# A change to a kernel

A Trainium2 kernel in raw Bass. Each change is traced through the code before it is run; then its result is given, and at the end why.

## The inputs

From the reference program:

~~~python
D_MODEL = 1024
BATCH = 1
SEQ = 512
DEPTH = 1
MEM_LEN = 256
MLA_HEADS = 8
MLA_Q_RANK = 384
MLA_KV_RANK = 128
MLA_NOPE = 64
MLA_ROPE = 32
MLA_V = 64
Q_BLOCK = 128
RET_HEADS = 4
RET_DK = 64
RET_DV = 128
RET_CHUNK = 128
X_HEADS = 4
X_DH = 128
N_BRANCH = 3
PEER_HEADS = 8
PEER_N_KEYS = 128
PEER_N_EXPERTS = PEER_N_KEYS * PEER_N_KEYS
PEER_TOPK = 16
PEER_DQ = 256
PEER_DHALF = PEER_DQ // 2
PEER_TOKEN_BLOCK = 128
ROPE_BASE = 10000.0
EPS = 1e-6
IN_SPLITS = (MLA_Q_RANK, MLA_KV_RANK, MLA_ROPE,
             RET_HEADS * RET_DK, RET_HEADS * RET_DK, RET_HEADS * RET_DV, RET_HEADS * RET_DV,
             X_HEADS * X_DH, N_BRANCH * D_MODEL)
IN_COLS = sum(IN_SPLITS)
kernel_name = "hybrid_mla_retention_memxattn_peer"
~~~

The reference program's inputs, by name, type and shape:

~~~text
x: float32 [1, 512, 1024]
mem: float32 [1, 256, 1024]
positions: int32 [1, 512]
attn_norm_g: float32 [1, 1024]
w_in: float32 [1, 1024, 5664]
mla_q_norm_g: float32 [1, 384]
w_uq: float32 [1, 384, 768]
mla_kv_norm_g: float32 [1, 128]
w_ukv: float32 [1, 128, 1024]
mla_qn_g: float32 [1, 96]
mla_kn_g: float32 [1, 96]
w_o_mla: float32 [1, 512, 1024]
ret_gn_g: float32 [1, 4, 128]
w_o_ret: float32 [1, 512, 1024]
mem_norm_g: float32 [1, 1024]
w_mem_kv: float32 [1, 1024, 1024]
x_qn_g: float32 [1, 128]
x_kn_g: float32 [1, 128]
w_o_cross: float32 [1, 512, 1024]
w_out: float32 [1, 1024, 1024]
ffn_norm_g: float32 [1, 1024]
peer_w_q: float32 [1, 1024, 2048]
peer_keys: float32 [1, 8, 2, 128, 128]
peer_u: float32 [1, 16384, 1024]
peer_v: float32 [1, 16384, 1024]
~~~

## The kernel

This version passes the check below. Parts that the changes do not touch are left out, as marked.

~~~python
from contextlib import ExitStack
import numpy as np
import concourse.bass as bass
from concourse import mybir
F32 = mybir.dt.float32
I32 = mybir.dt.int32
U32 = mybir.dt.uint32
ALU = mybir.AluOpType
ACT = mybir.ActivationFunctionType
AX = mybir.AxisListType
P = 128
D = 1024
S = 512
M = 256
T = S // P
KD = D // P
HA, NOPE, ROPE, VD = 8, 64, 32, 64
QK = NOPE + ROPE
QR, KVR = 384, 128
HR, RK, RV = 4, 64, 128
HX, XD = 4, 128
HP, NK, TOP = 8, 128, 16
EPS = 1e-6
SPLITS = (QR, KVR, ROPE, HR * RK, HR * RK, HR * RV, HR * RV, HX * XD, 3 * D)
OFF = [sum(SPLITS[:i]) for i in range(len(SPLITS))]
(C_Q, C_KV, C_KR, R_Q, R_K, R_V, R_G, X_Q, GATES) = OFF
COLS = sum(SPLITS)
CHUNKS = 12
CW = COLS // CHUNKS
EARLY = 6
LATE = ((CHUNKS - 2, 1), (CHUNKS - 2, 2), (CHUNKS - 2, 3), (CHUNKS - 1, 1), (CHUNKS - 1, 2), (CHUNKS - 1, 3))
UNITS = [(c, t) for c in range(EARLY, CHUNKS) for t in range(T) if (c, t) not in LATE] + list(LATE)
FIRST_LATE = len(UNITS) - len(LATE)
SLOT = KD * 512
NEG = -1e30
ATT_SCALE = QK ** -0.5
MEM_SCALE = XD ** -0.5
RING = 4
GAIN_LOADS, CONSTANT_LOADS = 5, 7
TWO_PI = 6.283185307179586
# ... lines 41 to 43 left out
PI_LOW = 3.1415925
ROUND = 12582912.0
GELU_A, GELU_B = 0.7978845608028654, 0.044715
K_ID = 0
K_DECAY = K_ID + P
K_XI = K_DECAY + HR * P
K_ZETA = K_XI + HR * P
K_IOTA = K_ZETA + HR
K_INV = K_IOTA + TOP
K_END = K_INV + 48
FRONT_USES = ([("cT", 4), ("xqT", 5), ("q0", 2), ("q1", 3), ("kv0", 2), ("kv1", 3),
# ... lines 55 to 62 left out
SETUP_USES = {2: EARLY, 3: EARLY, 4: EARLY, 5: EARLY, 6: 4, 7: 4}
BANK, ORDER, PER_BANK = {}, {}, {b: 0 for b in SETUP_USES}
# ... lines 65 to 67 left out
EVENTS = {"c_stats": 6, "c_rstd": 1, "c_normed": 6, "r_roped": 1, "kz": 1, "rg_tanh": 1,
          "qk_roped": 1, "ro_stats": 4, "ro_done": 1, "p_exp": HA, "gate_tanh": 3, "merged": 1, "mem_max": 2,
          "f_stats": 1, "f_rstd": 1, "xn_scaled": 1, "xn_done": 1, "best_sub": 1, "best_exp": 1, "handed": 1, "handed_rest": 1}
LAST_PRODUCT = ["kv1", "y0b", "y1b", "y2b", "ha", "hb", "pq0", "pq1", "pq2", "pq3"]
CHUNKS_PER_TILE = len(LAST_PRODUCT)
KEPT = HP - 2
DVE_LINKS = 150
PEER_LINKS = HP * 3
STEPS = (["stats", "latent_rstd", "latent_scale", "turn_latents", "turn_ret", "q_proj", "kv_proj", "ret_scores",
# ... lines 77 to 81 left out
         + ["top3", "choice3", "place3"])
STEP = {name: i for i, name in enumerate(STEPS)}
QUANTUM = 2
QUANTA = (HP - 1) * TOP // QUANTUM
WEIGHTS = [1.8 if i >= STEP["query1"] else 1.0 for i in range(len(STEPS))]
PLACE = [sum(WEIGHTS[:i]) / (sum(WEIGHTS) + 1) for i in range(len(STEPS))]
UNITS_AFTER = {"stats": 2, "latent_rstd": 1, "latent_scale": 1, "kv_proj": 1, "ret_scores": 1, "qk_stats": 1,
               "ret_out": 1, "qk_norm": 1, "qk_rope": 1, **{f"att{i}": 1 for i in range(HA - 1)}, "att_out": 1,
               "score3": 2, "top3": 4}
assert sum(UNITS_AFTER.values()) == len(UNITS)
def build(nc, a, out):
    with ExitStack() as ctx:
        def sb(name, shape, dt=F32):
            return ctx.enter_context(nc.sbuf_tensor(name, shape, dt))
        def sem(name):
            return ctx.enter_context(nc.semaphore(name))
        wring = sb("wring", [P, 2, SLOT])
        ub = sb("ub", [P, RING, D])
        vb = sb("vb", [P, RING, D])
        pa = sb("pa", [P, GATES])
# ... lines 102 to 109 left out
        work = sb("work", [P, 4096])
# ... lines 111 to 141 left out
        ps = [ctx.enter_context(nc.psum_tensor(f"bank{b}", [P, 512], F32)) for b in range(8)]
        proj = nc.dram_tensor("proj_scratch", (S, COLS), F32, kind="Internal").ap()
# ... lines 144 to 152 left out
        scores = work[:, 0:2048].rearrange("p (h n) -> p h n", n=NK)
        cand = work[:, 2048:4096].rearrange("p (h n) -> p h n", n=TOP * TOP)
        hot = work[:, 0:2048].rearrange("p (h k j) -> p h k j", k=TOP, j=TOP)
        kTh = kT[:, :].rearrange("p (h s) -> p h s", s=S)
        memT = kT[:, 0:KD * M].rearrange("p (k m) -> p k m", m=M)
        memN = kT[:, KD * M:KD * M + 2 * D].rearrange("p (m d) -> p m d", d=D)
        xT = ub[:, :, :].rearrange("p r d -> p (r d)").rearrange("p (k s) -> p k s", s=S)
        stage = vb[:, :, :].rearrange("p r d -> p (r d)")[:, 0:2 * T * CW].rearrange("p (b t n) -> p b t n", b=2, t=T)
        pqT, cT, res = ssb, oT, merged
        rqT, rkT = mT[0:RK, 0:HR, :], mT[0:RK, HR:2 * HR, :]
        inner = merged[:, 0:HR * P].rearrange("p (h n) -> p h n", n=P)
        rxT = merged[0:RK, HR * P:2 * HR * P].rearrange("p (h n) -> p h n", n=P)
        rstd_x, rstd_m, c_st, qk_st = small[:, 0:4], small[:, 4:6], small[:, 8:14], small[:, 16:32]
        ro_st, f_st, mem_st, l_att = small[:, 32:36], small[:, 36:37], small[:, 40:42], small[:, 48:56]
# ... lines 167 to 174 left out
        w_in = [sem("weights_in_0"), sem("weights_in_1")]
        full = {b: sem(f"psum_full_{b}") for b in SETUP_USES}
        drained = {b: sem(f"psum_drained_{b}") for b in SETUP_USES}
        ev = {n: sem("ev_" + n) for n in EVENTS}
        s_parked = [sem("stage_parked_0"), sem("stage_parked_1")]
        s_pa, s_gt, s_h, s_mask = sem("projection_in"), sem("gates_in"), sem("residual_in"), sem("mask_in")
        s_sums, s_rope = sem("setup_sums"), sem("setup_rope")
        s_rstd, s_angles, s_mem_g, s_mem_keys = sem("setup_rstd"), sem("setup_angles"), sem("setup_mem_gain"), sem("memory_keys")
        s_x_g, s_ready = sem("setup_x_gain"), sem("setup_ready")
        units_done, unit_drained = sem("gate_units_done"), [sem("gate_unit_drained_0"), sem("gate_unit_drained_1")]
        dve_chain, act_chain = sem("dve_chain"), sem("act_chain")
        peer_chain = sem("peer_chain")
        u_in = [sem(f"u_in_{r}") for r in range(RING)]
        v_in = [sem(f"v_in_{r}") for r in range(RING)]
        dots, gelu_in, gelu_tanh = sem("dots_done"), sem("gelu_in"), sem("gelu_tanh")
        s_wts, s_diag, v_used = sem("weights_ready"), sem("diag_ready"), sem("v_used")
        s_taken, s_out = sem("sum_taken"), sem("out_stored")
        FULL = {name: full[b] for name, b in BANK.items()}
        DRAINED = {name: drained[b] for name, b in BANK.items()}
        def bank_free(name, t):
            return DRAINED[name], SETUP_USES[BANK[name]] + t * PER_BANK[BANK[name]] + ORDER[name]
        def computed(name, t):
            return FULL[name], SETUP_USES[BANK[name]] + t * PER_BANK[BANK[name]] + ORDER[name] + 1
        def in_sbuf(name, t):
            return DRAINED[name], SETUP_USES[BANK[name]] + t * PER_BANK[BANK[name]] + ORDER[name] + 1
        def event(name, t, k=None):
            return ev[name], t * EVENTS[name] + (EVENTS[name] if k is None else k)
        def key_tiles(t):
            return 1 if isinstance(t, int) else T
        def units_before(c):
            return sum(1 for chunk, _ in UNITS[:FIRST_LATE] if chunk < c)
        block = ctx.enter_context(nc.Block())
        @block.sync
        def _(sp):
            def w_in_chunk(i, b):
                if isinstance(i, int):
                    sp.wait_ge(full[7], 2 * b + 1)
                else:
                    sp.wait_ge(full[5], 2 * i + b - 1)
                    sp.nop(nofuse=True)
                sp.dma_start(wring[:, b, 0:KD * CW].rearrange("p (k n) -> p k n", n=CW),
                             a["w_in"][2 * i + b] if isinstance(i, int) else
                             a["w_in"][bass.ds(2 * i + b, 1), :, :, :].rearrange("o p k n -> p (o k) n"))\
                    .then_inc(w_in[b], 16)
            def gate_chunk(c, late=False):
                if late:
                    sp.wait_ge(*computed(("pq2", "pq3")[c % 2], 0))
                elif c == EARLY:
                    sp.wait_ge(full[5], EARLY)
                elif c == EARLY + 1:
                    sp.wait_ge(*computed("kv1", 0))
                else:
                    sp.wait_ge(units_done, units_before(c - 1))
                b = c % 2 if late else (c + 1) % 2
                sp.dma_start(wring[:, b, 0:KD * CW].rearrange("p (k n) -> p k n", n=CW), a["w_in"][c])\
                    .then_inc(w_in[b], 16)
            def park(i, b):
                for t in range(T):
                    sp.wait_ge(drained[2 + t], 2 * i + b + 1)
                sp.nop(nofuse=True)
                sp.dma_start(proj[:, bass.ds((2 * i + b) * CW, CW)].rearrange("(t p) n -> p t n", p=P),
                             stage[:, b, :, :]).then_inc(s_parked[b], 16)
            def park_gates(c, late=False):
                n = len(UNITS) if late and c == CHUNKS - 1 else FIRST_LATE + len(LATE) // 2 if late else units_before(c + 1)
                sp.wait_ge(unit_drained[0], (n + 1) // 2)
                sp.wait_ge(unit_drained[1], n // 2)
                t0, t1 = (1, T) if late else (0, 1) if (c, 1) in LATE else (0, T)
                sp.dma_start(proj[t0 * P:t1 * P, c * CW:(c + 1) * CW].rearrange("(t p) n -> p t n", p=P),
                             stage[:, c % 2, t0:t1, :]).then_inc(s_parked[c % 2], 16)
            for k, (name, n) in enumerate((("attn_norm_g", KD), ("mem_norm_g", KD), ("mla_q_norm_g", 3),
                                           ("mla_kv_norm_g", 1), ("x_qn_g", 1))):
                at = (0, KD, 2 * KD, 2 * KD + 3, 2 * KD + 4)[k]
                sp.dma_start(gcols[:, at:at + n], a[name]).then_inc(s_gains, 16)
            sp.dma_start(memT, a["memT"].rearrange("(k p) m -> p k m", p=P)).then_inc(s_memT, 16)
            for b in range(2):
                sp.dma_start(wring[:, b, :].rearrange("p (k n) -> p k n", n=512),
                             a["w_mem_kv"].rearrange("o (k p) n -> p (o k) n", p=P)[:, :, b * 512:b * 512 + 512])\
                    .then_inc(w_in[b], 16)
                if b:
                    continue
# ... lines 255 to 257 left out
                for dst, name in ((grow[:, :], "ffn_norm_g"), (gnrow[:, :], "ret_gn_g"), (qkrow[:, 0, :], "mla_qn_g"),
                                  (qkrow[:, 1, :], "mla_kn_g"), (mkrow[:, :], "x_kn_g")):
                    src = a[name]
                    if name == "ret_gn_g":
                        src = src.rearrange("o h d -> o (h d)")
                    sp.dma_start(dst, src.broadcast_to((P, src.shape[1]))).then_inc(s_const, 16)
            sp.dma_start(hx[:, :, :], a["x"].rearrange("o (t p) d -> p (o t) d", p=P)).then_inc(s_x, 16)
            sp.dma_start(xT, a["xT"].rearrange("(k p) s -> p k s", p=P)).then_inc(s_xT, 16)
            w_in_chunk(0, 0)
            sp.dma_start(keysT[:, :, :], a["keysT"]).then_inc(s_keys, 16)
# ... lines 268 to 272 left out
            def chunk_sources():
                for name in ("w_o_mla", "w_o_ret", "w_o_cross"):
                    yield a[name].rearrange("o (k p) n -> p (o k) n", p=P), 1024, 4
                w_out = a["w_out"].rearrange("o (k p) n -> p (o k) n", p=P)
                for c in range(2):
                    yield w_out[:, :, c * 512:c * 512 + 512], 512, 8
                w_q = a["peer_w_q"].rearrange("o (k p) n -> p (o k) n", p=P)
                for c in range(4):
                    yield w_q[:, :, c * 512:c * 512 + 512], 512, 8
            def weights(t, c):
                b = c % 2
                if c >= 2:
                    sp.wait_ge(*computed(LAST_PRODUCT[c - 2], t))
                else:
                    sp.wait_ge(*computed(LAST_PRODUCT[c - 2], t - 1))
                sp.nop(nofuse=True)
                load_weights(c)
            def load_weights(c):
                b = c % 2
                if c == 0:
                    sp.dma_start(wring[:, b, 0:3 * HA * QK].rearrange("p (k n) -> p k n", n=HA * QK),
                                 a["w_uq"].rearrange("o (k p) n -> p (o k) n", p=P)).then_inc(w_in[b], 16)
                    sp.dma_start(wring[:, b, 2304:2304 + 1024], a["w_ukv"].rearrange("o p n -> (o p) n"))\
                        .then_inc(w_in[b], 16)
                else:
                    src, n, k = list(chunk_sources())[c - 1]
                    sp.dma_start(wring[:, b, :].rearrange("p (k n) -> p k n", n=n), src).then_inc(w_in[b], 16)
            def front(t):
                rows = bass.ds(t * P, P)
                sp.wait_ge(*event("ro_done", t - 1))
                sp.nop(nofuse=True)
                sp.dma_start(pa[:, :], proj[rows, 0:GATES]).then_inc(s_pa, 16)
                sp.wait_ge(*in_sbuf(f"s{HA - 1}", t - 1))
                sp.nop(nofuse=True)
                sp.dma_start(mask[:, :], a["mask"][rows, :]).then_inc(s_mask, 16)
                sp.wait_ge(*event("handed_rest", t - 1))
                sp.nop(nofuse=True)
                sp.dma_start(h_next, a["x"].rearrange("o s d -> (o s) d")[rows, :]).then_inc(s_h, 16)
                weights(t, 0)
                weights(t, 1)
                for br in range(3):
                    sp.wait_ge(*in_sbuf(f"y{(br - 1) % 3}b", t if br else t - 1))
                    sp.nop(nofuse=True)
                    sp.dma_start(gt[:, :], proj[rows, GATES + br * D:GATES + br * D + D]).then_inc(s_gt, 16)
                    weights(t, 2 + br)
                for c in range(5, CHUNKS_PER_TILE):
                    weights(t, c)
            def store(t):
                sp.wait_ge(s_taken, t + 2)
                sp.nop(nofuse=True)
                sp.dma_start(out.rearrange("o s d -> (o s) d")[bass.ds(t * P, P), :], res[:, :]).then_inc(s_out, 16)
                sp.wait_ge(s_out, 16 * (t + 1))
                sp.nop(nofuse=True)
            def first_front():
                sp.wait_ge(full[5], EARLY - 1)
                load_weights(0)
                park(EARLY // 2 - 1, 0)
                gate_chunk(EARLY)
                park(EARLY // 2 - 1, 1)
                sp.dma_start(mask[:, :], a["mask"][0:P, :]).then_inc(s_mask, 16)
                for b in range(2):
                    sp.wait_ge(s_parked[b], 16 * (EARLY // 2))
                sp.dma_start(pa[:, :], proj[0:P, 0:GATES]).then_inc(s_pa, 16)
                sp.wait_ge(s_ready, 1)
                sp.dma_start(h_next, a["x"][0, 0:P, :]).then_inc(s_h, 16)
                for c in range(EARLY + 1, CHUNKS):
                    gate_chunk(c)
                    park_gates(c - 1)
                sp.wait_ge(units_done, units_before(CHUNKS - 1))
                load_weights(1)
                for br in range(3):
                    for b in range(2):
                        sp.wait_ge(s_parked[b], 16 * (EARLY // 2 + br + 1))
                    if br:
                        sp.wait_ge(*in_sbuf(f"y{br - 1}b", 0))
                    sp.dma_start(gt[:, :], proj[0:P, GATES + br * D:GATES + br * D + D]).then_inc(s_gt, 16)
                    if br == 0:
                        park_gates(CHUNKS - 1)
                        sp.wait_ge(units_done, FIRST_LATE)
                        load_weights(2)
                    else:
                        weights(0, 2 + br)
                for c in range(5, CHUNKS_PER_TILE):
                    weights(0, c)
                for c in (CHUNKS - 2, CHUNKS - 1):
                    gate_chunk(c, late=True)
                for c in (CHUNKS - 2, CHUNKS - 1):
                    park_gates(c, late=True)
                for b in range(2):
                    sp.wait_ge(s_parked[b], 16 * (CHUNKS // 2 + 1))
            first_front()
            with sp.Fori(1, T) as t:
                front(t)
                store(t - 1)
            store(T - 1)
        @block.gpsimd
        def _(pool):
            def gather(dst, table, t, h, k, arrived, used):
                n = t * (HP * TOP) + h * TOP + k
                pool.wait_ge(used, n + 1)
                pool.nop(nofuse=True)
                pool.indirect_dma_start(dst[:, k % RING, :], None, table, bass.IndirectOffsetOnAxis(
                    ap=idx[:, h * TOP + k:h * TOP + k + 1], axis=0)).then_inc(arrived[k % RING], 16)
            def head(u=None, v=None):
                for k in range(TOP):
                    if u:
                        gather(ub, a["peer_u"], *u, k, u_in, dots)
                    if v:
                        gather(vb, a["peer_v"], *v, k, v_in, v_used)
            def heads(t):
                for h in range(1, HP):
                    if h == KEPT:
                        pool.wait_ge(*event("handed_rest", t))
                    head((t, h), (t, h - 1))
            pool.wait_ge(*event("handed", 0))
            pool.wait_ge(units_done, len(UNITS))
            head((0, 0))
            for b in range(2):
                pool.wait_ge(s_parked[b], 16 * (CHUNKS // 2 + 1))
            with pool.Fori(1, T) as t:
                heads(t - 1)
                pool.wait_ge(*event("handed", t))
                head((t, 0), (t - 1, HP - 1))
            heads(T - 1)
            head(v=(T - 1, HP - 1))
        @block.scalar
        def _(act):
            A = nc.scalar.activation
            def setup():
                act.wait_ge(s_memN, 16)
                for m in range(2):
                    if m:
                        act.wait_ge(s_sums, m)
                    A(merged[:, :], memN[:, m, :], ACT.Square, scale=D ** -0.5,
                      accum_out=rstd_m[:, m:m + 1]).then_inc(s_sums, 1)
                act.wait_ge(s_x, 16)
                for t in range(T):
                    act.wait_ge(s_sums, 2 + t)
                    A(merged[:, :], hx[:, t, :], ACT.Square, scale=D ** -0.5,
                      accum_out=rstd_x[:, t:t + 1]).then_inc(s_sums, 1)
                act.wait_ge(s_angles, 1)
                for i in range(2):
                    A(rope[:, :, i, :], work[:, 192 * (1 + i):192 * (2 + i)].rearrange("p (t n) -> p t n", n=48),
                      ACT.Sin).then_inc(s_rope, 1)
            def drain_projection(i):
                for b in range(2):
                    for t in (0, 2):
                        act.wait_ge(full[2 + t], 2 * i + b + 1)
                        if not isinstance(i, int):
                            act.wait_ge(s_parked[b], 16 * i)
                        A(stage[:, b, t, :], ps[2 + t][:, 0:CW], ACT.Copy, scale=rstd_x[:, t:t + 1])\
                            .then_inc(drained[2 + t], 1)
            def gate_unit(u):
                c, t = UNITS[u]
                if u % 2 and u < FIRST_LATE:
                    return
                act.wait_ge(units_done, u + 1)
                act.wait_ge(s_parked[c % 2], 16 * (c // 2 if u < FIRST_LATE else CHUNKS // 2))
                A(stage[:, c % 2, t, :], ps[u % 2][:, 0:CW], ACT.Copy, scale=rstd_x[:, t:t + 1])\
                    .then_inc(unit_drained[u % 2], 1)
            setup()
            act.wait_ge(s_rstd, 1)
            drain_projection(0)
            with act.Fori(1, EARLY // 2) as i:
                drain_projection(i)
            def gate_tanh(t, br):
                act.wait_ge(s_gt, 16 * (3 * t + br + 1))
                A(gt[:, :], gt[:, :], ACT.Tanh, scale=0.5).then_inc(ev["gate_tanh"], 1)
            def front(t):
                yield STEP["stats"]
# ... lines 443 to 445 left out
                for j, (at, n) in enumerate(parts):
                    A(tmp[:, junk[j]:junk[j] + n], pa[:, at:at + n], ACT.Square, scale=n ** -0.5,
                      accum_out=c_st[:, j:j + 1]).then_inc(ev["c_stats"], 1)
                A(rth[:, :], pa[:, R_G:R_G + 512], ACT.Tanh, scale=0.5).then_inc(ev["rg_tanh"], 1)
                yield STEP["latent_scale"]
                act.wait_ge(*event("c_rstd", t))
                for j, (at, n) in enumerate(parts):
                    A(pa[:, at:at + n], pa[:, at:at + n], ACT.Copy, scale=c_st[:, j:j + 1]).then_inc(ev["c_normed"], 1)
                yield STEP["turn_latents"]
                act.wait_ge(*computed("cT", t))
# ... lines 456 to 460 left out
                bank = ps[BANK["xqT"]]
                A(xqT[:, :, :], bank[:, :], ACT.Copy, scale=gcols[:, 2 * KD + 4:2 * KD + 5]).then_inc(DRAINED["xqT"], 1)
                yield STEP["ret_out"]
                act.wait_ge(*computed("ro", t))
# ... lines 465 to 498 left out
                act.wait_ge(*computed("roT", t))
                A(oT[:, :, :], ps[BANK["roT"]][:, :], ACT.Copy, scale=0.5).then_inc(DRAINED["roT"], 1)
                gate_tanh(t, 1)
                yield STEP["mem_probs"]
                for h in range(HX):
                    act.wait_ge(*event("mem_max", t, h // 2 + 1))
                    ins = A(ssb[:, h // 2, (h % 2) * M:(h % 2) * M + M], ps[6 + h // 2][:, (h % 2) * M:(h % 2) * M + M],
                            ACT.Exp, scale=MEM_SCALE, bias=mmax[:, h:h + 1], accum_out=l_mem[:, h:h + 1])
# ... lines 507 to 523 left out
                act.wait_ge(*in_sbuf("hb", t))
                A(tmp[:, :], h_next, ACT.Square, scale=D ** -0.5, accum_out=f_st).then_inc(ev["f_stats"], 1)
                yield STEP["xn"]
                act.wait_ge(*event("f_rstd", t))
                A(xn_next, h_next, ACT.Copy, scale=f_st).then_inc(ev["xn_scaled"], 1)
                yield STEP["turn_xn"]
                for i in range(2):
                    act.wait_ge(*computed(f"xT{i}", t))
                    nc.scalar.copy(mT[:, 4 * i:4 * i + 4, :], ps[BANK[f"xT{i}"]][:, :]).then_inc(DRAINED[f"xT{i}"], 1)
                for c in range(4):
                    yield STEP[f"query_end{c}"]
# ... lines 535 to 539 left out
                yield STEP["choice3"]
                act.wait_ge(*event("best_sub", t))
                A(besub, besub, ACT.Exp).then_inc(ev["best_exp"], 1)
            def peer_tanh(t, h):
                act.wait_ge(gelu_in, t * HP + h + 1)
                A(acts[:, 2, :], acts[:, 2, :], ACT.Tanh, scale=GELU_A).then_inc(gelu_tanh, 1)
            def peer(u, v, k0):
                for k in range(k0, k0 + QUANTUM):
                    if v:
                        t, h = v
                        n = t * (HP * TOP) + h * TOP + k
                        if k == 0:
                            act.wait_ge(s_wts, t * HP + h + 1)
                        act.wait_ge(v_used, n + 1)
                        A(diag[:, k % RING, :], ident, ACT.Copy, scale=wts[:, h % 2, k:k + 1]).then_inc(s_diag, 1)
                if u and k0 + QUANTUM == TOP:
                    peer_tanh(*u)
            weave(front, peer, gate_unit, act)
        @block.tensor
        def _(pe):
            mm, tr = nc.tensor.matmul, nc.tensor.transpose
            def project(i, b):
                pe.wait_ge(w_in[b], 16 * (i + 2))
                w = wring[:, b, 0:KD * CW].rearrange("p (k n) -> p k n", n=CW)
                for t in range(T):
                    if b or not isinstance(i, int):
                        pe.wait_ge(drained[2 + t], 2 * i + b)
                    for k in range(KD):
                        ins = mm(ps[2 + t][:, 0:CW], xT[:, k, t * P:(t + 1) * P], w[:, k, :],
                                 start=(k == 0), stop=(k == KD - 1))
                    ins.then_inc(full[2 + t], 1)
            def gate_unit(u):
                c, t = UNITS[u]
                if u < FIRST_LATE:
                    b, loads = (c + 1) % 2, c // 2 + (4 if c % 2 else 2)
                else:
                    b, loads = c % 2, 1 + CHUNKS // 2 + 5 + (2 if c % 2 == 0 else 1)
                pe.wait_ge(w_in[b], 16 * loads)
                if u >= 2:
                    pe.wait_ge(unit_drained[u % 2], u // 2)
                w = wring[:, b, 0:KD * CW].rearrange("p (k n) -> p k n", n=CW)
                for k in range(KD):
                    ins = mm(ps[u % 2][:, 0:CW], xT[:, k, t * P:(t + 1) * P], w[:, k, :],
                             start=(k == 0), stop=(k == KD - 1))
                ins.then_inc(units_done, 1)
                if u == len(UNITS) - 1:
                    pe.wait_ge(unit_drained[0], len(UNITS) // 2)
                    pe.wait_ge(unit_drained[1], len(UNITS) // 2)
            def memory_product(j):
                c, m = divmod(j, 2)
                pe.wait_ge(w_in[c], 16)
                if j >= 2:
                    pe.wait_ge(drained[6 + j % 2], 2)
                w = wring[:, c, :].rearrange("p (k n) -> p k n", n=512)
                for k in range(KD):
                    ins = mm(ps[6 + j % 2][:, :], memT[:, k, m * P:(m + 1) * P], w[:, k, :],
                             start=(k == 0), stop=(k == KD - 1))
                ins.then_inc(full[6 + j % 2], 1)
            def memory_turn(j):
                pe.wait_ge(s_mem_keys, j + 1)
                for h in range(2):
                    ins = tr(ps[6 + j % 2][:, h * P:(h + 1) * P], tmp[:, 256 * j + h * XD:256 * j + (h + 1) * XD], ident)
                ins.then_inc(full[6 + j % 2], 1)
# ... lines 603 to 618 left out
                project(i, 1)
            def weights(t, c):
                b = c % 2
                if c == 0 and isinstance(t, int):
                    pe.wait_ge(w_in[b], 16 * (1 + EARLY // 2 + 2))
                else:
                    setup_loads = 1 + CHUNKS // 2 + (0 if isinstance(t, int) else 1)
                    pe.wait_ge(w_in[b], 16 * (setup_loads + (2 if b == 0 else 1) + t * (6 if b == 0 else 5) + c // 2))
                return wring[:, b, :]
            def turn(bank, src, n, rows=P):
                for j in range(n):
                    ins = tr(bank[0:rows, j * P:(j + 1) * P], src(j), ident)
                return ins
            def branch_out(t, c, names, src):
                pe.wait_ge(*in_sbuf(src, t))
                w = weights(t, c).rearrange("p (k n) -> p k n", n=1024)
                for i, name in enumerate(names):
                    pe.wait_ge(*bank_free(name, t))
                    bank = ps[BANK[name]]
                    for k in range(4):
                        ins = mm(bank[:, :], oT[:, k, :], w[:, k, i * 512:i * 512 + 512], start=(k == 0), stop=(k == 3))
                    ins.then_inc(FULL[name], 1)
            def front(t):
                yield STEP["turn_latents"]
                pe.wait_ge(*event("c_normed", t))
                pe.wait_ge(*bank_free("cT", t))
                turn(ps[BANK["cT"]], lambda j: pa[:, C_Q + j * P:C_Q + (j + 1) * P], 4).then_inc(FULL["cT"], 1)
                pe.wait_ge(*bank_free("xqT", t))
                turn(ps[BANK["xqT"]], lambda j: pa[:, X_Q + j * P:X_Q + (j + 1) * P], 4).then_inc(FULL["xqT"], 1)
                yield STEP["turn_ret"]
                pe.wait_ge(*event("r_roped", t))
                for name, at in (("rqT", R_Q), ("rkT", R_K)):
                    pe.wait_ge(*bank_free(name, t))
                    pe.nop(nofuse=True)
                    turn(ps[BANK[name]], lambda j: pa[:, at + j * RK:at + (j + 1) * RK], 4, RK).then_inc(FULL[name], 1)
                yield STEP["q_proj"]
                pe.wait_ge(*in_sbuf("cT", t))
# ... lines 656 to 682 left out
                ins.then_inc(FULL["ro"], 1)
                pe.wait_ge(*event("kz", t))
                pe.wait_ge(*bank_free("rinc", t))
                for h in range(HR):
# ... lines 687 to 689 left out
                for step, names in (("turn_q", ("qT0", "qT1")), ("turn_k", ("kT0", "kT1"))):
                    yield STEP[step]
                    pe.wait_ge(*event("qk_roped", t))
                    for name in names:
                        at = ("qT0", "qT1", "kT0", "kT1").index(name)
                        pe.wait_ge(*bank_free(name, t))
                        turn(ps[BANK[name]], lambda j: qk[:, 4 * at + j, :], 4, QK).then_inc(FULL[name], 1)
                for step in range(HA + 3):
                    yield STEP[f"att{step}"]
# ... lines 699 to 805 left out
            def peer(u, v, k0):
                if not v:
                    return
                t, h = v
                if h == 0 and k0 == 0:
                    pe.wait_ge(s_taken, t + 1)
                for k in range(k0, k0 + QUANTUM):
                    n = t * (HP * TOP) + h * TOP + k
                    pe.wait_ge(s_diag, n + 1)
                    pe.wait_ge(v_in[k % RING], 16 * (t * (HP * TOP // RING) + h * (TOP // RING) + k // RING + 1))
                    for i in range(2):
                        ins = mm(ps[i][:, :], diag[:, k % RING, :], vb[:, k % RING, i * 512:i * 512 + 512],
                                 start=(h == 0 and k == 0), stop=(h == HP - 1 and k == TOP - 1))
                    ins.then_inc(v_used, 1)
            weave(front, peer, gate_unit, pe)
        @block.vector
        def _(dve):
            V = nc.vector
            def make_link(chain, base):
                state_ = {"n": 0}
                def link(ins, hold=False):
                    state_["n"] += 1
                    ins.then_inc(chain, 1)
                    dve.wait_ge(chain, base + state_["n"])
                    if hold:
                        dve.nop(nofuse=True)
                return link, state_
            def rsqrt(link, x, n):
                y, s = nwt[:, 0:n], nwt[:, 16:16 + n]
                link(V.tensor_scalar(x, x, EPS, None, ALU.add))
                link(V.tensor_scalar(y.bitcast(U32), x.bitcast(U32), 1, None, ALU.logical_shift_right))
                link(V.tensor_scalar(y.bitcast(I32), y.bitcast(I32), -1.0, 1597463007.0, ALU.mult, ALU.add))
                for _ in range(3):
                    link(V.scalar_tensor_tensor(out=s, in0=y, scalar=-0.5, in1=y, op0=ALU.mult, op1=ALU.mult))
                    link(V.tensor_tensor(s, s, x, ALU.mult))
                    link(V.scalar_tensor_tensor(out=y, in0=s, scalar=1.5, in1=y, op0=ALU.add, op1=ALU.mult))
                return y
# ... lines 843 to 857 left out
            def memory_keys(j):
# ... lines 859 to 865 left out
                sqk = kz[:, :, :].rearrange("p h n -> p (h n)").rearrange("p (h n) -> p h n", n=XD)
                V.tensor_scalar(keys, kv[:, :, 0:XD], rstd_m[:, m:m + 1], None, ALU.mult).then_inc(drained[bank], 1)
                dve.wait_ge(drained[bank], use + 1)
                link(V.tensor_tensor(sqk, keys, keys, ALU.mult))
# ... lines 870 to 875 left out
            def memory_keys_out(j):
                c, m = divmod(j, 2)
                bank, use = 6 + j % 2, 2 * (j // 2)
                dve.wait_ge(full[bank], use + 2)
                V.tensor_copy(mkT[:, 2 * c:2 * c + 2, m * P:(m + 1) * P],
                              ps[bank][:, 0:256].rearrange("p (h n) -> p h n", n=P)).then_inc(drained[bank], 1)
# ... lines 882 to 899 left out
            def drain_projection(i, b):
                for t in (1, 3):
                    if not isinstance(i, int):
                        dve.wait_ge(s_parked[b], 16 * i)
                    dve.wait_ge(full[2 + t], 2 * i + b + 1)
                    V.tensor_scalar(stage[:, b, t, :], ps[2 + t][:, 0:CW], rstd_x[:, t:t + 1], None, ALU.mult)\
                        .then_inc(drained[2 + t], 1)
            def gate_unit(u):
                c, t = UNITS[u]
                if u % 2 == 0 or u >= FIRST_LATE:
                    return
                dve.wait_ge(units_done, u + 1)
                dve.wait_ge(s_parked[c % 2], 16 * (c // 2))
                V.tensor_scalar(stage[:, c % 2, t, :], ps[1][:, 0:CW], rstd_x[:, t:t + 1], None, ALU.mult)\
                    .then_inc(unit_drained[1], 1)
            dve.wait_ge(s_gains, 16 * GAIN_LOADS)
            dve.wait_ge(s_memT, 16)
            for k in range(KD):
                ins = V.tensor_scalar(memT[:, k, :], memT[:, k, :], gcols[:, KD + k:KD + k + 1], None, ALU.mult)
            ins.then_inc(s_mem_g, 1)
# ... lines 920 to 936 left out
            y = rsqrt(link, rstd_x, T)
            V.tensor_copy(rstd_x, y).then_inc(s_rstd, 1)
            dve.wait_ge(s_rstd, 1)
            angles()
# ... lines 941 to 943 left out
            with dve.Fori(1, EARLY // 2) as i:
                drain_projection(i, 0)
                drain_projection(i, 1)
            dve.wait_ge(s_rope, 2)
            V.memset(kT[:, :], 0.0).then_inc(s_ready, 1)
            setup_links = _n["n"]
# ... lines 950 to 1012 left out
            def spread(x, heads, n):
                return x.rearrange("p (h o) -> p h o", o=1).broadcast_to((P, heads, n))
            def front(t):
# ... lines 1016 to 1083 left out
                V.tensor_tensor(flat, flat, rth[:, :], ALU.mult).then_inc(ev["ro_done"], 1)
# ... lines 1085 to 1136 left out
                for c in range(4):
# ... lines 1138 to 1143 left out
                    place(link, t, c)
                dve.wait_ge(*event("best_exp", t))
                link(V.tensor_reduce(gsum, besub, AX.X, ALU.add))
                link(V.reciprocal(gsum, gsum))
# ... lines 1148 to 1151 left out
            def handoff(t):
                V.tensor_copy(idx[:, 0:KEPT * TOP], idxn[:, 0:KEPT * TOP])
                V.tensor_copy(gate[:, :], gaten[:, :])
                V.tensor_copy(xn_cur, xn_next).then_inc(ev["handed"], 1)
                dve.wait_ge(*event("handed", t))
            def handoff_rest(t):
                V.tensor_copy(idx[:, KEPT * TOP:], idxn[:, KEPT * TOP:])
                V.tensor_copy(h_cur, h_next).then_inc(ev["handed_rest"], 1)
                dve.wait_ge(*event("handed_rest", t))
            def peer(u, v, k0):
                if not u:
                    return
                t, h = u
                for k in range(k0, k0 + QUANTUM):
                    dve.wait_ge(u_in[k % RING], 16 * (t * (HP * TOP // RING) + h * (TOP // RING) + k // RING + 1))
                    V.tensor_tensor_reduce(out=ub[:, k % RING, :], in0=ub[:, k % RING, :], in1=xn_cur, scale=1.0,
                                           scalar=0.0, op0=ALU.mult, op1=ALU.add, accum_out=acts[:, 0, k:k + 1])\
                        .then_inc(dots, 1)
                if k0 + QUANTUM < TOP:
                    return
                link, n = make_link(peer_chain, t * PEER_LINKS + h * 3)
                dve.wait_ge(dots, RING + t * (HP * TOP) + (h + 1) * TOP)
                x, c = acts[:, 0, :], acts[:, 1, :]
                link(V.tensor_tensor(c, x, x, ALU.mult))
                link(V.tensor_scalar(c, c, GELU_B, 1.0, ALU.mult, ALU.add))
                V.tensor_tensor(acts[:, 2, :], c, x, ALU.mult).then_inc(gelu_in, 1)
                link(V.tensor_tensor(acts[:, 3, :], x, gate[:, h * TOP:(h + 1) * TOP], ALU.mult))
                dve.wait_ge(gelu_tanh, t * HP + h + 1)
                V.scalar_tensor_tensor(out=wts[:, h % 2, :], in0=acts[:, 2, :], scalar=1.0, in1=acts[:, 3, :],
                                       op0=ALU.add, op1=ALU.mult).then_inc(s_wts, 1)
            def finish(t):
                dve.wait_ge(v_used, RING + (t + 1) * HP * TOP)
                if isinstance(t, int):
                    dve.wait_ge(s_out, 16 * t)
                for i in range(2):
                    ins = V.tensor_tensor(res[:, i * 512:i * 512 + 512], ps[i][:, :], h_cur[:, i * 512:i * 512 + 512], ALU.add)
                ins.then_inc(s_taken, 1)
                dve.wait_ge(s_taken, t + 2)
            weave(front, peer, gate_unit, dve, handoff, handoff_rest, finish)
_LG = np.log(1.0 - 2.0 ** (-5.0 - np.arange(HR, dtype=np.float32))).astype(np.float32)
CHUNK_DECAY = [float(x) for x in np.exp(_LG * np.float32(P))]
def weave(front, peer, gate_unit, eng, handoff=None, handoff_rest=None, finish=None):
    steps, unit = front(0), 0
# ... lines 1195 to 1198 left out
        for _ in range(UNITS_AFTER.get(name, 0)):
            gate_unit(unit)
            unit += 1
    if handoff:
        handoff(0)
        handoff_rest(0)
    for k in range(0, TOP, QUANTUM):
        peer((0, 0), None, k)
    with eng.Fori(1, T) as t:
        steps = front(t)
        reached = next(steps)
        for q in range(QUANTA):
            h, k = divmod(q * QUANTUM, TOP)
# ... lines 1212 to 1228 left out
_DIRECT = ["x", "mem", "ffn_norm_g", "ret_gn_g", "mla_qn_g", "mla_kn_g", "x_kn_g", "w_uq", "w_ukv", "w_o_mla", "w_o_ret", "w_o_cross", "w_out",
           "w_mem_kv", "peer_w_q"]
def kernel(**inputs):
# ... lines 1232 to 1253 left out
    for at, d in ((K_INV, ROPE), (K_INV + ROPE // 2, RK)):
# ... lines 1255 to 1259 left out
    for name, arr in laid.items():
        arr = np.ascontiguousarray(arr)
        arrays["in_" + name] = arr
        aps[name] = nc.dram_tensor("in_" + name, arr.shape, mybir.dt.from_np(arr.dtype), kind="ExternalInput").ap()
    out = nc.dram_tensor("out_0", (1, S, D), F32, kind="ExternalOutput").ap()
# ... lines 1265 to 1268 left out
~~~

## The check

Each version is built for the chip and then run in the instruction-level simulator with its race detector on. The run must end, and the outputs must be finite and agree with the reference within bounds. A version can fail by a data race, a semaphore race, a deadlock, NaN or inf, wrong values, a read of memory that it has not written, or a refusal by the build. The simulator fills memory that was never written with NaN and refuses most reads of bytes that still belong to an earlier tile. The race detector takes semaphore waits and drains, with what follows from them, as order. Queue order serves between TensorE's matmuls and transposes, except in the row-tile case below; on another engine it does not order a compute instruction's write after an earlier compute instruction's read, whatever the distance. It also counts as data races, when nothing orders them, two engines on one PSUM bank and 32-partition quadrant, reads included; two matmuls from different row tiles of one tiling mode into one bank and quadrant; and two Pool instructions in which different Q7 cores both read or both write the same 16 partitions, the cores being counted from each operand's start partition. A wait on an engine's compute instruction covers its earlier compute instructions. Most reads of SBUF or PSUM bytes last written under another tensor's name are refused, padding included.

## Change 1, to the kernel above

~~~diff
--- before.py
+++ after.py
@@ -28,9 +28,10 @@
 CHUNKS = 12
 CW = COLS // CHUNKS
 EARLY = 6
-LATE = ((CHUNKS - 2, 1), (CHUNKS - 2, 2), (CHUNKS - 2, 3), (CHUNKS - 1, 1), (CHUNKS - 1, 2), (CHUNKS - 1, 3))
-UNITS = [(c, t) for c in range(EARLY, CHUNKS) for t in range(T) if (c, t) not in LATE] + list(LATE)
-FIRST_LATE = len(UNITS) - len(LATE)
+NEEDED = [(c, t) for c in range(EARLY, CHUNKS) for t in range(T if c < EARLY + 2 else 1)]
+LATE = [(c, t) for c in (CHUNKS - 2, CHUNKS - 1) for t in range(1, T)]
+FINAL = [(c, t) for c in (CHUNKS - 4, CHUNKS - 3) for t in range(1, T)]
+UNITS = NEEDED + LATE + FINAL
 SLOT = KD * 512
 NEG = -1e30
 ATT_SCALE = QK ** -0.5
@@ -85,10 +86,9 @@
 QUANTA = (HP - 1) * TOP // QUANTUM
 WEIGHTS = [1.8 if i >= STEP["query1"] else 1.0 for i in range(len(STEPS))]
 PLACE = [sum(WEIGHTS[:i]) / (sum(WEIGHTS) + 1) for i in range(len(STEPS))]
-UNITS_AFTER = {"stats": 2, "latent_rstd": 1, "latent_scale": 1, "kv_proj": 1, "ret_scores": 1, "qk_stats": 1,
-               "ret_out": 1, "qk_norm": 1, "qk_rope": 1, **{f"att{i}": 1 for i in range(HA - 1)}, "att_out": 1,
-               "score3": 2, "top3": 4}
-assert sum(UNITS_AFTER.values()) == len(UNITS)
+UNITS_AFTER = {"stats": 2, "latent_rstd": 1, "latent_scale": 1, "kv_proj": 1, "qk_stats": 1, "ret_out": 1, "qk_norm": 1,
+               "qk_rope": 1, "att0": 1, "att2": 1, "att4": 1, "score3": 2, "top3": 4}
+assert sum(UNITS_AFTER.values()) == len(NEEDED + LATE)
 def build(nc, a, out):
     with ExitStack() as ctx:
         def sb(name, shape, dt=F32):
@@ -156,8 +156,8 @@
         kTh = kT[:, :].rearrange("p (h s) -> p h s", s=S)
         memT = kT[:, 0:KD * M].rearrange("p (k m) -> p k m", m=M)
         memN = kT[:, KD * M:KD * M + 2 * D].rearrange("p (m d) -> p m d", d=D)
-        xT = ub[:, :, :].rearrange("p r d -> p (r d)").rearrange("p (k s) -> p k s", s=S)
-        stage = vb[:, :, :].rearrange("p r d -> p (r d)")[:, 0:2 * T * CW].rearrange("p (b t n) -> p b t n", b=2, t=T)
+        xT = vb[:, :, :].rearrange("p r d -> p (r d)").rearrange("p (k s) -> p k s", s=S)
+        stage = ub[:, :, :].rearrange("p r d -> p (r d)")[:, 0:2 * T * CW].rearrange("p (b t n) -> p b t n", b=2, t=T)
         pqT, cT, res = ssb, oT, merged
         rqT, rkT = mT[0:RK, 0:HR, :], mT[0:RK, HR:2 * HR, :]
         inner = merged[:, 0:HR * P].rearrange("p (h n) -> p h n", n=P)
@@ -181,6 +181,7 @@
         s_sums, s_rope = sem("setup_sums"), sem("setup_rope")
         s_rstd, s_angles, s_mem_g, s_mem_keys = sem("setup_rstd"), sem("setup_angles"), sem("setup_mem_gain"), sem("memory_keys")
         s_x_g, s_ready = sem("setup_x_gain"), sem("setup_ready")
+        s_extra = sem("first_gate_chunk_in")
         units_done, unit_drained = sem("gate_units_done"), [sem("gate_unit_drained_0"), sem("gate_unit_drained_1")]
         dve_chain, act_chain = sem("dve_chain"), sem("act_chain")
         peer_chain = sem("peer_chain")
@@ -201,8 +202,15 @@
             return ev[name], t * EVENTS[name] + (EVENTS[name] if k is None else k)
         def key_tiles(t):
             return 1 if isinstance(t, int) else T
-        def units_before(c):
-            return sum(1 for chunk, _ in UNITS[:FIRST_LATE] if chunk < c)
+        def unit_of(c, t):
+            return UNITS.index((c, t))
+        def unit_stage(u):
+            c, t = UNITS[u]
+            if (c, t) in FINAL:
+                return work[:, (u - unit_of(*FINAL[0])) * CW:(u - unit_of(*FINAL[0]) + 1) * CW]
+            if t and c == CHUNKS - 1:
+                return pa[:, (t - 1) * CW:t * CW]
+            return stage[:, c % 2, t, :]
         block = ctx.enter_context(nc.Block())
         @block.sync
         def _(sp):
@@ -216,16 +224,22 @@
                              a["w_in"][2 * i + b] if isinstance(i, int) else
                              a["w_in"][bass.ds(2 * i + b, 1), :, :, :].rearrange("o p k n -> p (o k) n"))\
                     .then_inc(w_in[b], 16)
-            def gate_chunk(c, late=False):
-                if late:
-                    sp.wait_ge(*computed(("pq2", "pq3")[c % 2], 0))
+            def gate_chunk(c, t):
+                b = c % 2
+                if (c, t) in FINAL:
+                    sp.wait_ge(units_done, unit_of(c + 2, t) + T - 1)
+                elif t:
+                    sp.wait_ge(*computed(("pq2", "pq3")[b], 0))
                 elif c == EARLY:
+                    sp.wait_ge(s_rope, 2)
+                    sp.dma_start(work[:, 0:KD * CW].rearrange("p (k n) -> p k n", n=CW), a["w_in"][c]).then_inc(s_extra, 16)
+                    return
+                elif c == EARLY + 1:
                     sp.wait_ge(full[5], EARLY)
-                elif c == EARLY + 1:
+                elif c == EARLY + 2:
                     sp.wait_ge(*computed("kv1", 0))
                 else:
-                    sp.wait_ge(units_done, units_before(c - 1))
-                b = c % 2 if late else (c + 1) % 2
+                    sp.wait_ge(units_done, unit_of(c - 1, 0))
                 sp.dma_start(wring[:, b, 0:KD * CW].rearrange("p (k n) -> p k n", n=CW), a["w_in"][c])\
                     .then_inc(w_in[b], 16)
             def park(i, b):
@@ -234,13 +248,22 @@
                 sp.nop(nofuse=True)
                 sp.dma_start(proj[:, bass.ds((2 * i + b) * CW, CW)].rearrange("(t p) n -> p t n", p=P),
                              stage[:, b, :, :]).then_inc(s_parked[b], 16)
-            def park_gates(c, late=False):
-                n = len(UNITS) if late and c == CHUNKS - 1 else FIRST_LATE + len(LATE) // 2 if late else units_before(c + 1)
+            def park_gates(c, t0):
+                u, t1 = unit_of(c, t0), T
+                while (c, t1 - 1) not in UNITS[u:u + T]:
+                    t1 -= 1
+                n = u + t1 - t0
                 sp.wait_ge(unit_drained[0], (n + 1) // 2)
                 sp.wait_ge(unit_drained[1], n // 2)
-                t0, t1 = (1, T) if late else (0, 1) if (c, 1) in LATE else (0, T)
-                sp.dma_start(proj[t0 * P:t1 * P, c * CW:(c + 1) * CW].rearrange("(t p) n -> p t n", p=P),
-                             stage[:, c % 2, t0:t1, :]).then_inc(s_parked[c % 2], 16)
+                if (c, t0) in FINAL:
+                    at = (u - unit_of(*FINAL[0])) * CW
+                    src = work[:, at:at + (t1 - t0) * CW].rearrange("p (t n) -> p t n", n=CW)
+                elif t0 and c == CHUNKS - 1:
+                    src = pa[:, 0:(t1 - t0) * CW].rearrange("p (t n) -> p t n", n=CW)
+                else:
+                    src = stage[:, c % 2, t0:t1, :]
+                sp.dma_start(proj[t0 * P:t1 * P, c * CW:(c + 1) * CW].rearrange("(t p) n -> p t n", p=P), src)\
+                    .then_inc(s_parked[c % 2], 16)
             for k, (name, n) in enumerate((("attn_norm_g", KD), ("mem_norm_g", KD), ("mla_q_norm_g", 3),
                                            ("mla_kv_norm_g", 1), ("x_qn_g", 1))):
                 at = (0, KD, 2 * KD, 2 * KD + 3, 2 * KD + 4)[k]
@@ -326,8 +349,9 @@
             def first_front():
                 sp.wait_ge(full[5], EARLY - 1)
                 load_weights(0)
+                gate_chunk(EARLY, 0)
                 park(EARLY // 2 - 1, 0)
-                gate_chunk(EARLY)
+                gate_chunk(EARLY + 1, 0)
                 park(EARLY // 2 - 1, 1)
                 sp.dma_start(mask[:, :], a["mask"][0:P, :]).then_inc(s_mask, 16)
                 for b in range(2):
@@ -335,10 +359,11 @@
                 sp.dma_start(pa[:, :], proj[0:P, 0:GATES]).then_inc(s_pa, 16)
                 sp.wait_ge(s_ready, 1)
                 sp.dma_start(h_next, a["x"][0, 0:P, :]).then_inc(s_h, 16)
-                for c in range(EARLY + 1, CHUNKS):
-                    gate_chunk(c)
-                    park_gates(c - 1)
-                sp.wait_ge(units_done, units_before(CHUNKS - 1))
+                for c in range(EARLY + 2, CHUNKS):
+                    park_gates(c - 2, 0)
+                    gate_chunk(c, 0)
+                park_gates(CHUNKS - 2, 0)
+                sp.wait_ge(units_done, len(NEEDED))
                 load_weights(1)
                 for br in range(3):
                     for b in range(2):
@@ -347,19 +372,22 @@
                         sp.wait_ge(*in_sbuf(f"y{br - 1}b", 0))
                     sp.dma_start(gt[:, :], proj[0:P, GATES + br * D:GATES + br * D + D]).then_inc(s_gt, 16)
                     if br == 0:
-                        park_gates(CHUNKS - 1)
-                        sp.wait_ge(units_done, FIRST_LATE)
+                        park_gates(CHUNKS - 1, 0)
+                        sp.wait_ge(units_done, unit_of(CHUNKS - 1, 0))
                         load_weights(2)
                     else:
                         weights(0, 2 + br)
                 for c in range(5, CHUNKS_PER_TILE):
                     weights(0, c)
                 for c in (CHUNKS - 2, CHUNKS - 1):
-                    gate_chunk(c, late=True)
+                    gate_chunk(c, 1)
                 for c in (CHUNKS - 2, CHUNKS - 1):
-                    park_gates(c, late=True)
+                    gate_chunk(c - 2, 1)
+                    park_gates(c, 1)
+                for c in (CHUNKS - 4, CHUNKS - 3):
+                    park_gates(c, 1)
                 for b in range(2):
-                    sp.wait_ge(s_parked[b], 16 * (CHUNKS // 2 + 1))
+                    sp.wait_ge(s_parked[b], 16 * (CHUNKS // 2 + 2))
             first_front()
             with sp.Fori(1, T) as t:
                 front(t)
@@ -385,10 +413,10 @@
                         pool.wait_ge(*event("handed_rest", t))
                     head((t, h), (t, h - 1))
             pool.wait_ge(*event("handed", 0))
+            pool.wait_ge(s_parked[0], 16 * (CHUNKS // 2 + 1))
+            pool.wait_ge(s_parked[1], 16 * (CHUNKS // 2))
+            head((0, 0))
             pool.wait_ge(units_done, len(UNITS))
-            head((0, 0))
-            for b in range(2):
-                pool.wait_ge(s_parked[b], 16 * (CHUNKS // 2 + 1))
             with pool.Fori(1, T) as t:
                 heads(t - 1)
                 pool.wait_ge(*event("handed", t))
@@ -424,11 +452,16 @@
                             .then_inc(drained[2 + t], 1)
             def gate_unit(u):
                 c, t = UNITS[u]
-                if u % 2 and u < FIRST_LATE:
+                if u % 2 and u < len(NEEDED):
                     return
                 act.wait_ge(units_done, u + 1)
-                act.wait_ge(s_parked[c % 2], 16 * (c // 2 if u < FIRST_LATE else CHUNKS // 2))
-                A(stage[:, c % 2, t, :], ps[u % 2][:, 0:CW], ACT.Copy, scale=rstd_x[:, t:t + 1])\
+                if (c, t) in FINAL:
+                    act.wait_ge(*event("handed", 0))
+                elif c == CHUNKS - 1 and t:
+                    act.wait_ge(*event("ro_done", 0))
+                else:
+                    act.wait_ge(s_parked[c % 2], 16 * (c // 2 if u < len(NEEDED) else CHUNKS // 2))
+                A(unit_stage(u), ps[u % 2][:, 0:CW], ACT.Copy, scale=rstd_x[:, t:t + 1])\
                     .then_inc(unit_drained[u % 2], 1)
             setup()
             act.wait_ge(s_rstd, 1)
@@ -568,16 +601,23 @@
                         ins = mm(ps[2 + t][:, 0:CW], xT[:, k, t * P:(t + 1) * P], w[:, k, :],
                                  start=(k == 0), stop=(k == KD - 1))
                     ins.then_inc(full[2 + t], 1)
+            def slot_loads(b):
+                return 1 + EARLY // 2 + (2 if b == 0 else 3)
             def gate_unit(u):
                 c, t = UNITS[u]
-                if u < FIRST_LATE:
-                    b, loads = (c + 1) % 2, c // 2 + (4 if c % 2 else 2)
+                b = c % 2
+                if c == EARLY:
+                    pe.wait_ge(s_extra, 16)
+                    w = work[:, 0:KD * CW].rearrange("p (k n) -> p k n", n=CW)
                 else:
-                    b, loads = c % 2, 1 + CHUNKS // 2 + 5 + (2 if c % 2 == 0 else 1)
-                pe.wait_ge(w_in[b], 16 * loads)
+                    w = wring[:, b, 0:KD * CW].rearrange("p (k n) -> p k n", n=CW)
+                    if u < len(NEEDED):
+                        loads = 1 + EARLY // 2 + (2 if b == 0 else 0) + (c - EARLY - (0 if b == 0 else 1)) // 2 + b
+                    else:
+                        loads = slot_loads(b) + 5 + (2 if b == 0 else 1) - b + (0 if (c, t) in LATE else 1)
+                    pe.wait_ge(w_in[b], 16 * loads)
                 if u >= 2:
                     pe.wait_ge(unit_drained[u % 2], u // 2)
-                w = wring[:, b, 0:KD * CW].rearrange("p (k n) -> p k n", n=CW)
                 for k in range(KD):
                     ins = mm(ps[u % 2][:, 0:CW], xT[:, k, t * P:(t + 1) * P], w[:, k, :],
                              start=(k == 0), stop=(k == KD - 1))
@@ -622,8 +662,8 @@
                 if c == 0 and isinstance(t, int):
                     pe.wait_ge(w_in[b], 16 * (1 + EARLY // 2 + 2))
                 else:
-                    setup_loads = 1 + CHUNKS // 2 + (0 if isinstance(t, int) else 1)
-                    pe.wait_ge(w_in[b], 16 * (setup_loads + (2 if b == 0 else 1) + t * (6 if b == 0 else 5) + c // 2))
+                    late = 0 if isinstance(t, int) else 2
+                    pe.wait_ge(w_in[b], 16 * (slot_loads(b) + late + (2 if b == 0 else 1) + t * (6 if b == 0 else 5) + c // 2))
                 return wring[:, b, :]
             def turn(bank, src, n, rows=P):
                 for j in range(n):
@@ -906,11 +946,11 @@
                         .then_inc(drained[2 + t], 1)
             def gate_unit(u):
                 c, t = UNITS[u]
-                if u % 2 == 0 or u >= FIRST_LATE:
+                if u % 2 == 0 or u >= len(NEEDED):
                     return
                 dve.wait_ge(units_done, u + 1)
                 dve.wait_ge(s_parked[c % 2], 16 * (c // 2))
-                V.tensor_scalar(stage[:, c % 2, t, :], ps[1][:, 0:CW], rstd_x[:, t:t + 1], None, ALU.mult)\
+                V.tensor_scalar(unit_stage(u), ps[1][:, 0:CW], rstd_x[:, t:t + 1], None, ALU.mult)\
                     .then_inc(unit_drained[1], 1)
             dve.wait_ge(s_gains, 16 * GAIN_LOADS)
             dve.wait_ge(s_memT, 16)
@@ -1202,6 +1242,8 @@
     if handoff:
         handoff(0)
         handoff_rest(0)
+    for unit in range(len(NEEDED + LATE), len(UNITS)):
+        gate_unit(unit)
     for k in range(0, TOP, QUANTUM):
         peer((0, 0), None, k)
     with eng.Fori(1, T) as t:
~~~

### Trace

1. The hunks in order.
 - Constants: `NEEDED`, `LATE`, `FINAL` and `UNITS` replace the old list. Chunks 8 and 9 now keep tiles 1 to 3 for the end.
 - `UNITS_AFTER`: fewer interleaved units, with a new assert.
 - `xT` moves to `vb` and `stage` moves to `ub`.
 - New semaphore `s_extra`.
 - `unit_of` and `unit_stage`: late staging of chunk 11 in `pa`, final staging in `work`.
 - `gate_chunk`: slot is now `c % 2`, with chunk 6 going to `work`.
 - `park_gates`: computes `t1` by a search, and picks a source.
 - `first_front`: reordered loads and parks, with a `s_parked` target of 8.
 - Pool: new waits before `head((0, 0))`.
 - ACT and DVE `gate_unit`: new waits and destinations.
 - PE: `slot_loads`, new `loads` formulas, new late term in `weights`.
 - `weave`: final units run after the handoff.

2. Unit list by hand. `NEEDED` is units 0-3 = (6,0..3), 4-7 = (7,0..3), 8 = (8,0), 9 = (9,0), 10 = (10,0), 11 = (11,0). `LATE` is 12-14 = (10,1..3) and 15-17 = (11,1..3). `FINAL` is 18-20 = (8,1..3) and 21-23 = (9,1..3). `UNITS_AFTER` sums to 2+10+2+4 = 18 = 12+6, so the assert holds.

3. Sizes. COLS = 5664, CW = 472, and KD*CW = 3776, which fits `work` at 4096. The final staging takes 6*472 = 2832 columns of `work`; the late staging of chunk 11 takes 1416 of `pa` (GATES = 2592). `stage` takes 2*4*472 = 3776 of `ub`'s 4096. All are in bounds.

4. Are the early slot counts right? `w_in[0]`: memory 1, early chunks 3, `load_weights(0)` 2, giving 6; chunk 8 gives 7, chunk 10 gives 8. PE waits 1+3+2+(c-6)//2 = 7 and 8. `w_in[1]`: 4, then chunk 7 gives 5, chunk 9 gives 6, chunk 11 gives 7; PE waits 4+(c-7)//2+1 = 5, 6, 7. The left-out setup loads are bounded by the passing formulas, which give the same 4-load base. These agree.

5. Are the early slot overwrites held back? Chunk 7 overwrites slot 1 after `full[5]` reaches EARLY, when the last early product is done. Chunk 8 waits for `kv1`. Chunk 9 waits `units_done` 8, so unit 7 has read slot 1. Chunk 10 waits 9 and chunk 11 waits 10. `load_weights(2)` waits 11, so unit 10 is done with slot 0. PE completes matmuls in order, so each wait covers the reads.

6. Chunk 6 in `work`: `sp.wait_ge(s_rope, 2)` follows both Sin reads of `work`, and PE waits `s_extra` 16. Other setup users of `work` are partly in left-out `angles`; no finding rests on that.

7. `park_gates(c, t0)` by trips. The loop is `while (c, t1 - 1) not in UNITS[u:u + T]: t1 -= 1`, with t1 starting at 4.
 - (6,0): u=0, slice 0..3 holds (6,3); t1=4, n=4. Waits are 2 and 2.
 - (7,0): u=4, t1=4, n=8. Waits are 4 and 4.
 - (8,0): u=8, slice is (8,0),(9,0),(10,0),(11,0); t1 falls to 1, n=9. Waits are 5 and 4, met by units 0..8.
 - (9,0): u=9, slice is (9,0),(10,0),(11,0),(10,1); t1=1, n=10. Waits are 5 and 5.
 - (10,0): u=10, slice `UNITS[10:14]` is (10,0),(11,0),(10,1),(10,2). (10,3) is absent, so t1=3; (10,2) is present, so the search stops there. n = 10+3-0 = 13.

8. Does the last one matter? The waits become `sp.wait_ge(unit_drained[0], 7)` and `sp.wait_ge(unit_drained[1], 6)`. `unit_drained[0]` rises once per even unit: 0, 2, 4, 6, 8, 10 give 6. The seventh increment is unit 12, which is (10,1).

9. Can unit 12 be drained while the sync queue stands there? Unit 12 is issued after "score3", since 12 units are spent by "att4". Its matmuls wait for `w_in[0]` at 16*(6+5+2) = 16*13. The thirteenth load is `gate_chunk(10, 1)`, which sits in `first_front` after `park_gates(CHUNKS - 2, 0)`, `load_weights(1)` and all other weights. Nothing else issues loads into `w_in[0]`. The sync engine executes its waits in program order, so it never reaches that load.

10. Does PE stop sooner still? `branch_out` calls `weights(t, c)`; for c=1 it waits `w_in[1]` at 16*(7+1) = 16*8, while the count is 7 until `load_weights(1)`. That call is also behind the blocked wait. PE cannot pass its first output product, and with it ACT, DVE and Pool stop. The cycle is sync on unit 12's drain, unit 12 on PE, and PE on sync's load.

11. Is the point certainly reached? The loop for c=8..11 needs units 0..9 drained, with parks of 3+1+1 per parity. Unit 10 wants `s_parked[0]` at 16*5 (early 3, chunks 6 and 8), and unit 11 wants `s_parked[1]` at 16*5 (early 3, chunks 7 and 9). Both arrive before the blocked wait, so all needed units drain and no further progress follows.

12. Remaining places. Late slot 1: `w_in[1]` is 7 after chunk 11, 12 after weights 1,3,5,7,9, and 13 after the late chunk 11. PE computes `slot_loads(1) + 5 + 1 - 1` = 12 for (11,1), already met by the peer query load. Its reads of slot 1 would be unordered with the DMA that writes late chunk 11; the final (9,1) waits 13 where 14 is needed. The `- b` is one load short, confirmed by `weights` at t=1: 7+2+1+5 = 15 = 14+1. This is a data race, but it lies after the point where PE has stopped.

13. Pool: `s_parked[0]` 7 covers late chunk 10 leaving `ub`, `s_parked[1]` 6 covers (11,0); late 11 is staged in `pa`. `vb` gathers wait for 24 units, so xT is no longer read. Final staging in `work` waits for "handed". No fault appears there.

14. Weighing. Two faults stand. The wait in `park_gates(10, 0)` is met first and on every schedule, because the search takes (10,1) and (10,2) for part of the chunk's first park. The short slot 1 wait is later and not reached in execution. Could an earlier race be met? The swapped `ub` and `vb` uses before this point keep the same waits as analysed, and none was found. The forecast is a hang, with sync waiting for `unit_drained[0]` at 7 and PE waiting for weights that sync has yet to issue.

Verdict before the run: it deadlocks (chance of passing: 2 in 100).

### Result

The version deadlocked.

~~~text
DeadlockException: Deadlock detected!
simulate(): machine quiescent with 17 timeline(s) still parked — deadlock:
  Core 0: ACT waits for SP, SP waits for ACT.
  The program has branches, so an instruction said to be still to come may never run.
  Core 0: ACT is stuck at I-3394 (Activation, kernel.py:473): gates_in (Sem145) is 0 and must be >= 16. SP I-182 (DMACopy, kernel.py:373) would add 16, but comes 4 instructions after I-176, where SP is stuck; 5 more instructions would add to it.
  Core 0: SP is stuck at I-176 (EventSemaphore, just before kernel.py:265): gate_unit_drained_0 (Sem158) is 6 and must be >= 7. ACT I-3446 (Activation, kernel.py:464) would 
~~~

## Trying a fix

Steps 7 to 9 found it: SP's `gate_unit_drained_0`, 6 of 7, is `park_gates(10, 0)`; ACT's `gates_in`, 0 of 16, follows. The text is cut. The search must match positions. Step 12's `- b` goes too, and the eighth `s_parked` increments need ordering behind the seventh, which Pool counts.

~~~diff
--- before.py
+++ after.py
@@ -251,5 +251,5 @@
             def park_gates(c, t0):
                 u, t1 = unit_of(c, t0), T
-                while (c, t1 - 1) not in UNITS[u:u + T]:
+                while UNITS[u + t1 - t0 - 1] != (c, t1 - 1):
                     t1 -= 1
                 n = u + t1 - t0
@@ -386,4 +386,5 @@
                     park_gates(c, 1)
                 for c in (CHUNKS - 4, CHUNKS - 3):
+                    sp.wait_ge(s_parked[c % 2], 16 * (CHUNKS // 2 + 1))
                     park_gates(c, 1)
                 for b in range(2):
@@ -615,5 +616,5 @@
                         loads = 1 + EARLY // 2 + (2 if b == 0 else 0) + (c - EARLY - (0 if b == 0 else 1)) // 2 + b
                     else:
-                        loads = slot_loads(b) + 5 + (2 if b == 0 else 1) - b + (0 if (c, t) in LATE else 1)
+                        loads = slot_loads(b) + 5 + (2 if b == 0 else 1) + (0 if (c, t) in LATE else 1)
                     pe.wait_ge(w_in[b], 16 * loads)
                 if u >= 2:
~~~

Chunk 10's first park now takes one tile and waits for 6 and 5 drains, which units 0 to 10 supply. Slot 1 waits become 13 and 14, matching its loads. The added waits need only seven parks already issued, so they cannot block; they order the eighth increments after those Pool counts. The remaining risk is a left-out user of `work` while chunk 6 lies there, or another fault the deadlock hid. Chance of passing: 78 in 100.

The patched version passed the check.

The pass confirms that the three edits together suffice; no run tested the slot 1 count or the `s_parked` waits alone, and the patched version was not run on a chip. The deadlock is cured. The forecast's "order the eighth increments after those Pool counts" fits `s_parked[0]`; on `s_parked[1]` Pool counts six. That wait adds order that nothing printed needs.

## Why change 1 failed

The deciding rule comes from the code: SP runs its waits and DMA issues in program order, so a wait may not need a drain whose own inputs SP loads further on. Before the change, `(0, 1) if (c, 1) in LATE` chose the single tile and `units_before` counted the drains. The Trainium skill's page on debugging hangs lists unsatisfiable semaphore waits as a cause, so a chip would likely hang too (not run).

The trace in hindsight. The forecast of a hang was right; steps 7 to 9 decided it.

Step 1: "ACT and DVE `gate_unit`: new waits"; DVE's wait lines do not change. Its cut-off, now `u >= len(NEEDED)`, and its destination expression change.

Step 9: "Nothing else issues loads into `w_in[0]`"; SP's weights 2, 4, 6 and 8 do, taking it from 8 to 12.

Step 10 derives ACT's stop from PE; the message shows ACT waiting on SP directly.

Step 13: "No fault appears there"; had the failing version run on, the parks of late chunk 10 and final chunk 8 could both have been in flight on `s_parked[0]`, so increments of both could have met Pool's wait for 7. Step 14's "Two faults stand" leaves this one out. The patched version orders them; the race itself was never shown by a run.

Step 12's short count was real but unreached, and the patched version removes it. Step 6 left `angles` open.

To carry over. When a list of work units is reordered, evaluate any search over a slice of it for every call, and check that the drain count it yields includes no unit whose own loads come after that wait in the same queue.
